# A change to a kernel

A Trainium2 kernel in Tile. Each change is traced through the code before it is run; then its result is given, and at the end why.

## The inputs

From the reference program:

~~~python
D_MODEL = 1024
BATCH = 1
SEQ = 256
DEPTH = 2
N_MEM = 256
N_MIXERS = 2
D_MIX = D_MODEL
XA_HEADS = 4
XA_HEAD_DIM = D_MODEL // 16
D_XA = XA_HEADS * XA_HEAD_DIM
D_TOK = D_MIX - D_XA
CONV_WIDTH = 3
ML_HEADS = 4
ML_HEAD_DIM = D_TOK // ML_HEADS
ML_CHUNK = 64
QK_CONV_WIDTH = 4
D_FF = 256 * int(math.ceil(8 * D_MODEL / 3 / 256))
LN_EPS = 1e-5
DEEPNORM_ALPHA = (2.0 * DEPTH) ** 0.25
DEEPNORM_BETA = (8.0 * DEPTH) ** -0.25
N_CONV_LAYERS = (DEPTH + 1) // 2
N_MLSTM_LAYERS = DEPTH // 2
D_IN_CONV = 3 * D_TOK + D_XA
D_IN_MLSTM = 4 * D_TOK + 2 * ML_HEADS + D_XA
kernel_name = "hybrid_shortconv_mlstm_memxattn_macaron_deepnorm"
_drawn_inputs = setup_inputs
def setup_inputs(seed: int = 0) -> dict:
    key = jax.random.key(seed)
    ks = jax.random.split(key, 20)
    nrm = jax.random.normal
    f32 = jnp.float32
    x = nrm(ks[0], (BATCH, SEQ, D_MODEL), f32)
    mem = nrm(ks[1], (BATCH, N_MEM, D_MODEL), f32)
    ln_g = 1.0 + 0.02 * nrm(ks[2], (DEPTH, 3, D_MODEL), f32)
    ln_b = 0.02 * nrm(ks[3], (DEPTH, 3, D_MODEL), f32)
    ffn_w_gate = nrm(ks[4], (DEPTH, 2, D_MODEL, D_FF), f32) * D_MODEL ** -0.5
    ffn_w_up = nrm(ks[5], (DEPTH, 2, D_MODEL, D_FF), f32) * D_MODEL ** -0.5
    ffn_w_down = nrm(ks[6], (DEPTH, 2, D_FF, D_MODEL), f32) * (D_FF ** -0.5 * DEEPNORM_BETA)
    w_kv_mem = nrm(ks[7], (DEPTH, D_MODEL, 2 * D_XA), f32) * D_MODEL ** -0.5
    w_out = nrm(ks[8], (DEPTH, D_MIX, D_MODEL), f32) * (D_MIX ** -0.5 * DEEPNORM_BETA)
    w_in_conv = nrm(ks[9], (N_CONV_LAYERS, D_MODEL, D_IN_CONV), f32) * D_MODEL ** -0.5
    conv_w = nrm(ks[10], (N_CONV_LAYERS, CONV_WIDTH, D_TOK), f32) * CONV_WIDTH ** -0.5
    w_in_mlstm = nrm(ks[11], (N_MLSTM_LAYERS, D_MODEL, D_IN_MLSTM), f32) * D_MODEL ** -0.5
    w_in_mlstm = w_in_mlstm.at[:, :, 4 * D_TOK:4 * D_TOK + 2 * ML_HEADS].multiply(0.1)
    b_i = 0.1 * nrm(ks[12], (N_MLSTM_LAYERS, ML_HEADS), f32)
    b_f = jnp.linspace(3.0, 6.0, ML_HEADS, dtype=f32) + 0.1 * nrm(ks[13], (N_MLSTM_LAYERS, ML_HEADS), f32)
    b_gates = jnp.concatenate([b_i, b_f], -1)
    qk_conv_w = nrm(ks[14], (N_MLSTM_LAYERS, QK_CONV_WIDTH, 2 * D_TOK), f32) * QK_CONV_WIDTH ** -0.5
    head_norm_g = 1.0 + 0.02 * nrm(ks[15], (N_MLSTM_LAYERS, ML_HEADS, ML_HEAD_DIM), f32)
    return {"x": x, "mem": mem, "ln_g": ln_g, "ln_b": ln_b,
            "ffn_w_gate": ffn_w_gate, "ffn_w_up": ffn_w_up, "ffn_w_down": ffn_w_down,
            "w_kv_mem": w_kv_mem, "w_out": w_out,
            "w_in_conv": w_in_conv, "conv_w": conv_w,
            "w_in_mlstm": w_in_mlstm, "b_gates": b_gates,
            "qk_conv_w": qk_conv_w, "head_norm_g": head_norm_g}
def setup_inputs(seed=0):
    import zlib
    import numpy as np
    out = dict(_drawn_inputs(seed))
    spreads = {}
    factors = {}
    for name, (base, spread) in spreads.items():
        noise = np.random.default_rng([zlib.crc32(name.encode()), seed]).standard_normal(out[name].shape)
        drawn = base * np.exp(spread * noise) if base else spread * noise
        out[name] = __import__('jax').numpy.asarray(drawn.astype(out[name].dtype))
    for name, factor in factors.items():
        out[name] = (out[name] * factor).astype(out[name].dtype)
    return out
~~~

## The kernel

This version passes the check below.

~~~python
from contextlib import ExitStack
import concourse.bass as bass
import concourse.tile as tile
from concourse import mybir
from concourse.masks import make_identity
from concourse._compat import with_exitstack
F32 = mybir.dt.float32
F32R = mybir.dt.float32r
AF = mybir.ActivationFunctionType
ALU = mybir.AluOpType
AX = mybir.AxisListType
P = 128
T = 256
D = 1024
KC = D // P
DFF = 2816
NG = DFF // 256
DTOK = 768
DH = 192
NH = 4
ALPHA = 4.0 ** 0.25
EPS = 1e-5
TAIL = 3
SPLIT = 1024
WARM = 16
@with_exitstack
def trunk(ctx: ExitStack, tc: tile.TileContext, d, out):
    nc = tc.nc
    pe, act, dve, pool = nc.tensor, nc.scalar, nc.vector, nc.gpsimd
    consts = ctx.enter_context(tc.tile_pool(name="consts", bufs=1))
    rawp = ctx.enter_context(tc.tile_pool(name="rawp", bufs=3))
    wp = ctx.enter_context(tc.tile_pool(name="wp", bufs=5))
    actp = ctx.enter_context(tc.tile_pool(name="actp", bufs=2))
    hp = ctx.enter_context(tc.tile_pool(name="hp", bufs=5))
    zp = ctx.enter_context(tc.tile_pool(name="zp", bufs=2))
    lnp = ctx.enter_context(tc.tile_pool(name="lnp", bufs=1))
    tp = ctx.enter_context(tc.tile_pool(name="tp", bufs=8))
    sp = ctx.enter_context(tc.tile_pool(name="sp", bufs=3))
    psy = ctx.enter_context(tc.tile_pool(name="psy", bufs=4, space=bass.MemoryType.PSUM))
    psm = ctx.enter_context(tc.tile_pool(name="psm", bufs=4, space=bass.MemoryType.PSUM))
    def ybank(name):
        return psy.tile([P, 512], F32, tag="y", name=name)
    def mbank(name):
        return psm.tile([P, 512], F32, tag="mm", name=name)
    def tmp(name):
        return tp.tile([P, 512], F32, tag="t", name=name)
    pieces = []
    def downs_after(g, xs):
        if g < max(xs, 1) or g > NG - TAIL:
            return []
        return list(range(g)) if g == xs else [g - 1]
    def ffn_pieces(l, j, xs):
        for g in range(NG):
            for kh in range(2):
                pieces.append((("gu", l, j, g, kh), d["wgu"][l, j, g, kh], 2048))
            for q in downs_after(g, xs):
                pieces.append((("wd", l, j, q), d["wd"][l, j, q], 2048))
        for g in range(NG - TAIL, NG):
            pieces.append((("wd", l, j, g), d["wd"][l, j, g], 2048))
    ffn_pieces(0, 0, 0)
    pieces.append((("mem",), d["memT"], 2048))
    for q in range(4):
        pieces.append((("kv", q), d["wkv"][q], 2048))
    for i in range(10):
        pieces.append((("wc", i), d["wconv"][i], 2048))
    for i in range(4):
        pieces.append((("wo", 0, i), d["wout"][0, i], 2048))
    ffn_pieces(0, 1, 2)
    ffn_pieces(1, 0, 2)
    for i in range(4):
        pieces.append((("wop", i), d["wop"][i], 1552))
    order = [("wm", 0), ("wv", 0, 0), ("wv", 0, 1)] + [("wm", i) for i in (1, 4, 2, 5, 3, 6)]
    for key in order + [("wv", 1, 0), ("wv", 1, 1)]:
        src = d["wm"][key[1]] if key[0] == "wm" else d["wv"][key[1], key[2]]
        pieces.append((key, src, 2048 if key[0] == "wm" else 1536))
    for i in range(4):
        pieces.append((("wo", 1, i), d["wout"][1, i], 2048))
    ffn_pieces(1, 1, 2)
    state = {"next": 0, "used": 0}
    made = {}
    def split(raw, h, l):
        act.activation(h, raw, AF.Copy)
        dve.tensor_sub(l, raw, h.bitcast(F32))
    def new_act(name):
        return actp.tile([P, KC, 2, T], F32R, tag="a", name=name)
    def split_act(raw, a, k0, n):
        split(raw.rearrange("p (k t) -> p k t", k=n), a[:, k0:k0 + n, 0], a[:, k0:k0 + n, 1])
    def trace_piece(first=False):
        n = state["next"]
        if n >= len(pieces):
            return
        key, src, width = pieces[n]
        raw = rawp.tile([P, 2048], F32, tag="raw", name=f"raw{n}")
        state["next"] = n + 1
        if key == ("mem",):
            nc.sync.dma_start(raw, src)
            made[key] = new_act("memT")
            for q in range(2):
                split_act(raw[:, 1024 * q:1024 * q + 1024], made[key], 4 * q, 4)
            return
        h = wp.tile([P, 2048], F32R, tag="wh", name=f"wh{n}")
        l = wp.tile([P, 2048], F32R, tag="wl", name=f"wl{n}")
        made[key] = (h, l)
        if first:
            return raw, src, h, l
        if n >= 6:
            nc.sync.dma_start(raw[:, :width], src)
        for c in range(0, width, SPLIT):
            s = slice(c, min(c + SPLIT, width))
            if n < 6:
                nc.sync.dma_start(raw[:, s], src[:, s])
            split(raw[:, s], h[:, s], l[:, s])
    def get(*key):
        while state["next"] < len(pieces) and state["next"] <= state["used"] + 1:
            trace_piece()
        assert pieces[state["used"]][0] == key, (pieces[state["used"]][0], key)
        state["used"] += 1
        return made.pop(key)
    warm = consts.tile([P, 256], F32R, name="warm")
    dve.memset(warm.bitcast(F32), 0.0)
    act.activation(warm[:, :1], warm[:, :1].bitcast(F32), AF.Silu)
    wb = mbank("warm")
    for _ in range(WARM):
        pe.matmul(wb[:, :256], warm[:, :P], warm, start=True, stop=True)
    x_raw = [zp.tile([P, D], F32, tag="z", name=f"xraw{q}") for q in range(2)]
    x0 = new_act("x0")
    first = [trace_piece(first=True) for _ in range(2)]
    for k in range(KC):
        xr = x_raw[k // 4][:, (k % 4) * T:(k % 4) * T + T]
        nc.sync.dma_start(xr, d["xT"][:, k * T:(k + 1) * T])
        raw, src, h, l = first[k // 4]
        s = slice((k % 4) * 512, (k % 4) * 512 + 512)
        nc.sync.dma_start(raw[:, s], src[:, s])
        split_act(xr, x0, k, 1)
        split(raw[:, s], h[:, s], l[:, s])
    cur = {"x": x0}
    ident = consts.tile([P, P], F32, name="ident")
    make_identity(nc, ident)
    xnat = consts.tile([P, 2, D], F32, name="xnat")
    cw = consts.tile([P, 6, 3], F32, name="cw")
    qcw = consts.tile([P, 12, 4], F32, name="qcw")
    bg = consts.tile([P, 8], F32, name="bg")
    mhalf = consts.tile([P, NH], F32, name="mhalf")
    pool.memset(mhalf, -0.5)
    def mm3(o, a, b, start, stop):
        ah, al = a
        bh, bl = b
        pe.matmul(o, ah, bh, start=start, stop=False)
        pe.matmul(o, ah, bl, start=False, stop=False)
        pe.matmul(o, al, bh, start=False, stop=stop)
    def mmw(bank, w, a, start, stop):
        pe.matmul(bank, w[0], a.rearrange("p c t -> p (c t)"), start=start, stop=False)
        pe.matmul(bank[:, :T], w[1], a[:, 0], start=False, stop=stop)
    def comb(o, bank):
        act.activation(o, bank[:, T:], AF.Copy)
        dve.tensor_add(o, o, bank[:, :T])
    def tsl(t):
        return slice(t * P, (t + 1) * P)
    def xpart(k, t):
        return cur["x"][:, k, 0, tsl(t)], cur["x"][:, k, 1, tsl(t)]
    def load_ln(i):
        gb = lnp.tile([P, 2, D], F32, tag="gb", name=f"gb{i}")
        nc.sync.dma_start(gb, bass.AP(tensor=d["lngb"].tensor, offset=d["lngb"].offset + i * 2 * D,
                                      ap=[[0, P], [1, 2 * D]]))
        return gb
    def rstd_of(var, n, name):
        v = sp.tile([P, n], F32, tag="ve", name=name + "v")
        dve.tensor_scalar(v, var, EPS, None, op0=ALU.add)
        r = sp.tile([P, n], F32, tag="rs", name=name + "r")
        pool.tensor_tensor(r, v, mhalf[:, :n], op=ALU.pow)
        return r
    lns = {}
    def ln_half(i, t, h, y):
        if h == 0:
            lns[i, t] = (zp.tile([P, D], F32, tag="z", name=f"z{i}_{t}"),
                         sp.tile([P, 2, 6], F32, tag="st", name=f"st{i}_{t}"))
        z, st = lns[i, t]
        s = slice(512 * h, 512 * h + 512)
        dve.scalar_tensor_tensor(z[:, s], xnat[:, t, s], ALPHA, y, op0=ALU.mult, op1=ALU.add)
        dve.bn_stats(st[:, h, :], z[:, s])
    def ln_finish(i, t, gb, nx):
        z, st = lns.pop((i, t))
        mv = sp.tile([P, 2], F32, tag="mv", name=f"mv{i}_{t}")
        dve.bn_aggr(mv, st)
        r = rstd_of(mv[:, 1:2], 1, f"ln{i}_{t}")
        for h in range(2):
            s = slice(512 * h, 512 * h + 512)
            dve.scalar_tensor_tensor(z[:, s], z[:, s], mv[:, 0:1], gb[:, 0, s],
                                     op0=ALU.subtract, op1=ALU.mult)
            dve.scalar_tensor_tensor(xnat[:, t, s], z[:, s], r, gb[:, 1, s],
                                     op0=ALU.mult, op1=ALU.add)
            if nx is None:
                (nc.sync if h == 0 else nc.scalar).dma_start(out[tsl(t), s], xnat[:, t, s])
        def transposes():
            for h in range(2):
                b = mbank(f"xt{i}_{t}_{h}")
                for c in range(4):
                    k = 4 * h + c
                    pe.transpose(b[:, c * P:(c + 1) * P], xnat[:, t, k * P:(k + 1) * P], ident)
                to_parts(nx, 4 * h, 4, t, b)
        return transposes
    def norm_both(i, gb, nx, tail):
        tr = None
        for t in range(2):
            tail(t)
            tr = ln_finish(i, t, gb, nx)
            if t == 0 and nx is not None:
                tr()
        cur["x"], cur["pending"] = nx, tr
    def pending():
        cur.pop("pending")()
    def to_parts(a, k0, n, t, bank):
        bv = bank[:, :n * P].rearrange("p (c t) -> p c t", c=n)
        hh = a[:, k0:k0 + n, 0, tsl(t)]
        act.activation(hh, bv, AF.Copy)
        dve.tensor_sub(a[:, k0:k0 + n, 1, tsl(t)], bv, hh.bitcast(F32))
    def ffn(l, j, xs_groups, i, last=False):
        hT = {}
        y = {}
        def new_h(g):
            hT[g] = hp.tile([P, 2, 2, T], F32R, tag="h", name=f"h{l}{j}_{g}")
        def gu_ws(g, outer=False):
            w = [get("gu", l, j, g, 0), get("gu", l, j, g, 1)]
            new_h(g)
            banks = {}
            def mm(fc, m, k):
                if k == 0:
                    bank = ybank if outer and g == 0 else mbank
                    banks[fc, m] = bank(f"gu{l}{j}_{g}_{fc}{m}")
                c0 = (k % 4) * 512 + m * 256 + fc * P
                wk = w[k // 4]
                mmw(banks[fc, m], (wk[0][:, c0:c0 + P], wk[1][:, c0:c0 + P]), cur["x"][:, k],
                    k == 0, k == KC - 1)
            if outer:
                for k in range(KC):
                    for fc in range(2):
                        for m in range(2):
                            mm(fc, m, k)
            for fc in range(2):
                t_ = tmp(f"s{l}{j}_{g}_{fc}")
                for m in range(2):
                    if not outer:
                        for k in range(KC):
                            mm(fc, m, k)
                    comb(t_[:, m * 256:(m + 1) * 256], banks[fc, m])
                    if m == 0:
                        act.activation(t_[:, :256], t_[:, :256], AF.Silu)
                dve.scalar_tensor_tensor(t_[:, 256:], t_[:, :256], 0.5, t_[:, 256:],
                                         op0=ALU.mult, op1=ALU.mult)
                hh = hT[g][:, 0, fc, :]
                act.activation(hh, t_[:, 256:], AF.Copy)
                dve.tensor_sub(hT[g][:, 1, fc, :], t_[:, 256:], hh.bitcast(F32))
        xsw = {}
        def gu_xs(g, t, mid=None):
            if t == 0:
                xsw[g] = [get("gu", l, j, g, 0), get("gu", l, j, g, 1)]
                new_h(g)
            w = xsw[g]
            b = mbank(f"gx{l}{j}_{g}_{t}")
            for k in range(KC):
                wk = w[k // 4]
                s = slice((k % 4) * 512, (k % 4) * 512 + 512)
                mm3(b, xpart(k, t), (wk[0][:, s], wk[1][:, s]), k == 0, k == KC - 1)
                if k == 5 and mid:
                    mid()
            t_ = tmp(f"sx{l}{j}_{g}_{t}")
            act.activation(t_[:, :256], b[:, :256], AF.Silu)
            dve.scalar_tensor_tensor(t_[:, 256:], t_[:, :256], 0.5, b[:, 256:],
                                     op0=ALU.mult, op1=ALU.mult)
            def rest():
                hx(g, t, t_)
            return rest
        def hx(g, t, t_):
            tb = mbank(f"hx{l}{j}_{g}_{t}")
            for fc in range(2):
                pe.transpose(tb[:, fc * P:(fc + 1) * P], t_[:, 256 + fc * P:256 + (fc + 1) * P], ident)
            tv = tb[:, :256].rearrange("p (c t) -> p c t", c=2)
            hh = hT[g][:, 0, :, tsl(t)]
            act.activation(hh, tv, AF.Copy)
            dve.tensor_sub(hT[g][:, 1, :, tsl(t)], tv, hh.bitcast(F32))
        def down(g, t, hs, w):
            for fc in range(2):
                a = (hT[g][:, 0, fc, tsl(t)], hT[g][:, 1, fc, tsl(t)])
                for h in hs:
                    if (t, h) not in y:
                        y[t, h] = ybank(f"y{l}{j}_{t}{h}")
                    s = slice(fc * D + 512 * h, fc * D + 512 * h + 512)
                    mm3(y[t, h], a, (w[0][:, s], w[1][:, s]), g == 0 and fc == 0,
                        g == NG - 1 and fc == 1)
        late = []
        for t in range(2):
            for g in range(xs_groups):
                late.append(gu_xs(g, t, pending if (t, g) == (0, xs_groups - 1) else None))
                if len(late) > 1:
                    late.pop(0)()
        for g in range(NG):
            if g == 2:
                if i == 0:
                    late_loads()
                gb = load_ln(i)
            if g >= xs_groups:
                gu_ws(g, outer=(l, j) == (0, 0) and g < 2)
                while late:
                    late.pop(0)()
            for q in downs_after(g, xs_groups):
                w = get("wd", l, j, q)
                for t in range(2):
                    down(q, t, (0, 1), w)
        nx = None if last else new_act(f"x{i}")
        ws = {g: get("wd", l, j, g) for g in range(NG - TAIL, NG)}
        def tail(t):
            for h in range(2):
                for g in range(NG - TAIL, NG):
                    down(g, t, (h,), ws[g])
                ln_half(i, t, h, y[t, h])
        norm_both(i, gb, nx, tail)
    kvs = {}
    def mem_kv(mem):
        w = [get("kv", q) for q in range(4)]
        for l in range(2):
            kvs[l] = (consts.tile([P, 2, T], F32, name=f"kT{l}"), consts.tile([P, 2, T], F32, name=f"vm{l}"))
        for c in range(4):
            b = mbank(f"kb{c}")
            for k in range(KC):
                s = slice((k % 2) * D + c * P, (k % 2) * D + (c + 1) * P)
                wk = w[k // 2]
                mmw(b, (wk[0][:, s], wk[1][:, s]), mem[:, k], k == 0, k == KC - 1)
            comb(kvs[c // 2][0][:, c % 2], b)
        pending()
        for c in range(2):
            b = mbank(f"vb{c}")
            for k in range(KC):
                s = slice((k % 2) * D + 512, (k % 2) * D + 1024)
                wk = w[k // 2]
                mm3(b, (mem[:, k, 0, tsl(c)], mem[:, k, 1, tsl(c)]), (wk[0][:, s], wk[1][:, s]),
                    k == 0, k == KC - 1)
            for l in range(2):
                act.activation(kvs[l][1][:, c], b[:, l * 256:(l + 1) * 256], AF.Copy)
    def proj_direct(w, name, use, mid=None):
        b = mbank(name)
        for c in range(2):
            if c and mid:
                mid()
            o = b[:, c * T:(c + 1) * T]
            for k in range(KC):
                s = slice(k * 256 + c * P, k * 256 + (c + 1) * P)
                a = cur["x"][:, k]
                pe.matmul(o, w[0][:, s], a[:, 0], start=k == 0, stop=False)
                pe.matmul(o, w[0][:, s], a[:, 1], start=False, stop=False)
                pe.matmul(o, w[1][:, s], a[:, 0], start=False, stop=k == KC - 1)
            use(c, o)
    def proj_ws(w, name, use, mid=None):
        for c in range(2):
            if c and mid:
                mid()
            b = mbank(f"{name}_{c}")
            for k in range(KC):
                s = slice(k * 256 + c * P, k * 256 + (c + 1) * P)
                mmw(b, (w[0][:, s], w[1][:, s]), cur["x"][:, k], k == 0, k == KC - 1)
            use(c, b)
    def proj_to(o, w, name):
        proj_ws(w, name, lambda c, b: comb(o[:, c * T:(c + 1) * T], b))
    class Xattn:
        def __init__(self, l, w, mix, mid=None):
            self.l, self.mix = l, mix
            self.kT, self.v = kvs[l]
            self.qT = tmp(f"xqT{l}")
            self.p = {}
            def use(c, b):
                o = self.qT[:, c * T:(c + 1) * T]
                act.activation(o, b[:, T:], AF.Copy, scale=0.125)
                dve.scalar_tensor_tensor(o, b[:, :T], 0.125, o, op0=ALU.mult, op1=ALU.add)
            proj_ws(w, f"xq{l}", use, mid)
        def scores(self, c):
            sc = [ybank(f"sc{self.l}_{c}{e}") for e in range(2)]
            for t in range(2):
                for e in range(2):
                    r = slice(64 * e, 64 * e + 64)
                    pe.matmul(sc[e][:, t * 256:(t + 1) * 256],
                              self.qT[r, c * 256 + t * P:c * 256 + (t + 1) * P],
                              self.kT[r, c, :], start=True, stop=True)
            for e in range(2):
                n = f"{self.l}_{c}{e}"
                b = sc[e]
                nm = sp.tile([P, 2], F32, tag="nm", name="nm" + n)
                dve.tensor_reduce(nm, b.rearrange("p (t m) -> p t m", t=2), axis=AX.X, op=ALU.max,
                                  negate=True)
                p = tmp("p" + n)
                sm = sp.tile([P, 2], F32, tag="sm", name="sm" + n)
                for t in range(2):
                    act.activation(p[:, t * 256:(t + 1) * 256], b[:, t * 256:(t + 1) * 256], AF.Exp,
                                   bias=nm[:, t:t + 1], accum_out=sm[:, t:t + 1])
                ri = sp.tile([P, 2], F32, tag="ri", name="ri" + n)
                dve.reciprocal(ri, sm)
                for t in range(2):
                    dve.tensor_scalar_mul(p[:, t * 256:(t + 1) * 256], p[:, t * 256:(t + 1) * 256],
                                          ri[:, t:t + 1])
                self.p[c, e] = p
        def turn(self, c):
            for e in range(2):
                n = f"{self.l}_{c}{e}"
                p = self.p[c, e]
                tb = mbank("pT" + n)
                for mc in range(2):
                    for t in range(2):
                        pe.transpose(tb[:, mc * 256 + t * P:mc * 256 + (t + 1) * P],
                                     p[:, t * 256 + mc * P:t * 256 + (mc + 1) * P], ident)
                act.activation(p, tb, AF.Copy)
        def values(self, c):
            ob = ybank(f"xo{self.l}_{c}")
            for e in range(2):
                p = self.p.pop((c, e))
                h0 = (2 * c + e) * 64
                for mc in range(2):
                    pe.matmul(ob[64 * e:64 * e + 64, :256], self.v[:, mc, h0:h0 + 64],
                              p[:, mc * 256:(mc + 1) * 256], start=mc == 0, stop=mc == 1)
            hh = self.mix[:, 6 + c, 0]
            act.activation(hh, ob[:, :256], AF.Copy)
            dve.tensor_sub(self.mix[:, 6 + c, 1], ob[:, :256], hh.bitcast(F32))
    ORDER = [6, 7, 0, 1, 2, 3, 4, 5]
    class OutProj:
        def __init__(self, l, mix, i):
            self.l, self.mix, self.i = l, mix, i
            self.y, self.ws = {}, {}
        def part(self, q, t, hs):
            w = self.ws[q]
            for c in range(2):
                k = ORDER[2 * q + c]
                for h in hs:
                    if (t, h) not in self.y:
                        self.y[t, h] = ybank(f"yo{self.l}_{t}{h}")
                    s = slice(c * D + 512 * h, c * D + 512 * h + 512)
                    mm3(self.y[t, h], (self.mix[:, k, 0, tsl(t)], self.mix[:, k, 1, tsl(t)]),
                        (w[0][:, s], w[1][:, s]), q == 0 and c == 0, q == 3 and c == 1)
        def head(self, q=0):
            self.ws[q] = get("wo", self.l, q)
            for t in range(2):
                self.part(q, t, (0, 1))
        def rest(self, gb):
            first = len(self.ws)
            for q in range(first, 4):
                self.ws[q] = get("wo", self.l, q)
            nx = new_act(f"x{self.i}")
            def tail(t):
                for h in range(2):
                    for q in range(first, 4):
                        self.part(q, t, (h,))
                    ln_half(self.i, t, h, self.y[t, h])
            norm_both(self.i, gb, nx, tail)
    def conv_mixer(mix, between):
        for i in range(3):
            cg = tmp(f"cgs{i}")
            proj_to(cg, get("wc", 1 + 3 * i), f"cg{i}")
            between[i]()
            tt = tmp(f"ct{i}")
            proj_to(tt, get("wc", 2 + 3 * i), f"cx{i}")
            dve.tensor_mul(tt, cg, tt)
            r = tmp(f"cr{i}")
            for c in range(2):
                o = c * 256
                w = [cw[:, 2 * i + c, q:q + 1] for q in range(3)]
                act.activation(r[:, o:o + 256], tt[:, o:o + 256], AF.Copy, scale=w[2])
                for q, sh in ((0, 2), (1, 1)):
                    dve.scalar_tensor_tensor(r[:, o + sh:o + 256], tt[:, o:o + 256 - sh], w[q],
                                             r[:, o + sh:o + 256], op0=ALU.mult, op1=ALU.add)
            bt = tmp(f"cb{i}")
            proj_to(bt, get("wc", 3 + 3 * i), f"cb{i}")
            dve.tensor_mul(r, r, bt)
            rv = r.rearrange("p (c t) -> p c t", c=2)
            hh = mix[:, 2 * i:2 * i + 2, 0]
            act.activation(hh, rv, AF.Copy)
            dve.tensor_sub(mix[:, 2 * i:2 * i + 2, 1], rv, hh.bitcast(F32))
    lo, hi, al = slice(0, 64), slice(64, 128), slice(0, 128)
    HP = [((0, al), (1, lo)), ((1, hi), (2, al)), ((3, al), (4, lo)), ((4, hi), (5, al))]
    def mlstm_mixer(mix, i):
        hnb = rawp.tile([P, 2048], F32, tag="raw", name="hnb")
        nc.sync.dma_start(hnb[:, :DTOK], bass.AP(tensor=d["hng"].tensor, offset=d["hng"].offset,
                                                 ap=[[0, P], [1, DTOK]]))
        w = [get("wop", q) for q in range(4)]
        gn = sp.tile([P, 2, 8], F32, tag="gn", name="gn", bufs=1)
        ogs = None
        for t in range(2):
            banks = [ybank(f"op{t}{h}") for h in range(2)]
            for k in range(KC):
                for h in range(2):
                    n = 392 if h else 384
                    s = slice((k % 2) * 776 + 384 * h, (k % 2) * 776 + 384 * h + n)
                    mm3(banks[h][:, :n], xpart(k, t), (w[k // 2][0][:, s], w[k // 2][1][:, s]),
                        k == 0, k == KC - 1)
                if (t, k) == (0, 6):
                    pending()
            if ogs is None:
                ogt = lnp.tile([P, 2, D], F32, tag="gb", name="og").rearrange("p t c -> p (t c)")
                ogs = [ogt[:, q * DTOK:(q + 1) * DTOK] for q in range(2)]
            dve.tensor_add(gn[:, t], banks[1][:, 384:392], bg)
            for h in range(2):
                act.activation(ogs[t][:, 384 * h:384 * h + 384], banks[h][:, :384], AF.Sigmoid)
            pool.tensor_mul(ogs[t], ogs[t], hnb[:, :DTOK])
        rows = [zp.tile([P, D], F32, tag="z", name=f"rows{q}").rearrange("p (n t) -> p n t", n=4)
                for q in range(2)]
        pool.memset(rows[1][:NH, 2, :], 1.0)
        li, f, e, u = [rows[0][:NH, n, :] for n in range(4)]
        lf, tt, aa, mm_ = [rows[1][:NH, n, :] for n in range(4)]
        decays = rawp.tile([P, 2048], F32, tag="raw", name="decays")
        E = [decays[:, h * 384:(h + 1) * 384] for h in range(4)]
        def gate_rows():
            b = mbank("grows")
            for t in range(2):
                for m in range(2):
                    pe.transpose(b[:NH, m * T + t * P:m * T + (t + 1) * P], gn[:, t, 4 * m:4 * m + 4], ident)
            act.activation(rows[0][:NH, 0:2, :], b[:NH].rearrange("p (m t) -> p m t", m=2), AF.Copy)
            dve.scalar_tensor_tensor(tt, f, -1.0, f, op0=ALU.mult, op1=ALU.min)
            act.activation(e, tt, AF.Exp)
            dve.tensor_scalar(u, e, 1.0, None, op0=ALU.add)
            act.activation(lf, u, AF.Ln)
            dve.scalar_tensor_tensor(e, u, -1.0, e, op0=ALU.add, op1=ALU.subtract)
            dve.reciprocal(u, u)
            dve.tensor_mul(e, e, u)
            dve.scalar_tensor_tensor(tt, f, 0.0, e, op0=ALU.min, op1=ALU.add)
            dve.tensor_sub(lf, tt, lf)
            dve.tensor_tensor_scan(f, aa, lf, 0.0, op0=ALU.mult, op1=ALU.add)
            dve.tensor_sub(aa, li, f)
            dve.tensor_tensor_scan(tt, aa, aa, 0.0, op0=ALU.max, op1=ALU.max)
            dve.tensor_scalar(e, tt, -1.0, None, op0=ALU.mult)
            dve.tensor_sub(mm_, e, f)
        cols = sp.tile([P, 2, 8], F32, tag="cols", name="cols", bufs=1)
        ecol = sp.tile([P, 2, NH], F32, tag="ecol", name="ecol", bufs=1)
        def columns():
            cb = mbank("cols")
            for t in range(2):
                pe.transpose(cb[:, 8 * t:8 * t + NH], aa[:, tsl(t)], ident[:NH, :NH])
                pe.transpose(cb[:, 8 * t + NH:8 * t + 8], mm_[:, tsl(t)], ident[:NH, :NH])
            dve.tensor_copy(cols.rearrange("p t c -> p (t c)"), cb[:, :16])
            act.activation(ecol, cols[:, :, NH:], AF.Exp)
        def decay(h0):
            nb = mbank(f"negm{h0}")
            for h in (h0, h0 + 1):
                o = nb[:, (h - h0) * T:(h - h0) * T + T]
                pe.matmul(o, ident[:NH, h:h + 1].to_broadcast([NH, P]), e, start=True, stop=True)
                Et = E[h]
                for t in range(2):
                    dve.tensor_add(Et[:, 256 * t:256 * t + P], o[:, tsl(t)], mask)
                    act.activation(Et[:, 256 * t:256 * t + P], Et[:, 256 * t:256 * t + P], AF.Exp,
                                   bias=cols[:, t, h:h + 1])
                act.activation(Et[:, P:256], o[:, P:], AF.Exp, bias=cols[:, 0, h:h + 1])
        qk = [hp.tile([P, 2, 2, T], F32, tag="h", name=f"qk{n}") for n in range(3)]
        def qk_piece(which, i, mid=None):
            r = tmp(f"qr{which}{i}")
            def use(c, b):
                o = c * 256
                w = [qcw[:, 6 * which + 2 * i + c, q:q + 1] for q in range(4)]
                act.activation(r[:, o:o + 256], b, AF.Copy, scale=w[3])
                for q, sh in ((0, 3), (1, 2), (2, 1)):
                    dve.scalar_tensor_tensor(r[:, o + sh:o + 256], b[:, :256 - sh], w[q],
                                             r[:, o + sh:o + 256], op0=ALU.mult, op1=ALU.add)
            proj_direct(get("wm", (1 if which else 4) + i), f"qkp{which}{i}", use, mid)
            return lambda: act.activation(qk[i][:, which].rearrange("p c t -> p (c t)"), r, AF.Silu)
        def qkc(c, which, r, s):
            return qk[c // 2][r, which, c % 2, s]
        def mscores(h):
            b = ybank(f"ms{h}")
            for s in range(2):
                o = b[:, 0:256] if s == 0 else b[:, 256:384]
                ts_ = slice(0, 256) if s == 0 else slice(P, 256)
                for n, (c, r) in enumerate(HP[h]):
                    pe.matmul(o, qkc(c, 1, r, tsl(s)), qkc(c, 0, r, ts_), start=n == 0, stop=n == 1)
            dve.scalar_tensor_tensor(E[h][:, :384], b[:, :384], DH ** -0.5, E[h][:, :384],
                                     op0=ALU.mult, op1=ALU.mult)
        hts = {}
        def numer(t, a):
            if a == 0:
                hts[t] = zp.tile([P, DTOK], F32, tag="z", name=f"ht{t}")
            ht = hts[t]
            n = f"{t}{a}"
            r = sp.tile([P, 2], F32, tag="dn", name="dn" + n)
            st = sp.tile([P, 2, 6], F32, tag="hst", name="hst" + n)
            mv = sp.tile([P, 2, 2], F32, tag="hmv", name="hmv" + n)
            b = mbank("num" + n)
            bv = b[:, :386].rearrange("p (a e) -> p a e", a=2)
            for c in range(2):
                h = 2 * a + c
                for s in range(t + 1):
                    lhs = E[h][:, 256:384] if s == 1 else E[h][:, tsl(t)]
                    pe.matmul(bv[:, c, :], lhs, v1[s][:, h, :], start=s == 0, stop=s == t)
            dve.tensor_copy(r, bv[:, :, DH])
            dve.scalar_tensor_tensor(r, r, -1.0, r, op0=ALU.mult, op1=ALU.max)
            dve.tensor_tensor(r, r, ecol[:, t, 2 * a:2 * a + 2], op=ALU.max)
            dve.reciprocal(r, r)
            dve.tensor_tensor(ht[:, 384 * a:384 * a + 384].rearrange("p (a e) -> p a e", a=2),
                              bv[:, :, :DH], r[:, :, None].to_broadcast([P, 2, DH]), op=ALU.mult)
            for c in range(2):
                h = 2 * a + c
                dve.bn_stats(st[:, c, :], ht[:, DH * h:DH * h + DH])
                dve.bn_aggr(mv[:, c, :], st[:, c, :])
            rs = rstd_of(mv[:, :, 1], 2, "hn" + n)
            for c in range(2):
                s = slice(DH * (2 * a + c), DH * (2 * a + c) + DH)
                dve.tensor_scalar(ht[:, s], ht[:, s], mv[:, c, 0:1], rs[:, c:c + 1],
                                  op0=ALU.subtract, op1=ALU.mult)
            s = slice(384 * a, 384 * a + 384)
            dve.tensor_mul(ogs[t][:, s], ogs[t][:, s], ht[:, s])
        v1 = [hp.tile([P, NH, DH + 1], F32, tag="h", name=f"v1_{t}") for t in range(2)]
        for t in range(2):
            pool.memset(v1[t][:, :, DH:], 1.0)
        vw = {}
        def values(h, t):
            if t == 0:
                vw[h] = [get("wv", h, q) for q in range(2)]
            b = ybank(f"v{t}{h}")
            for k in range(KC):
                w = vw[h][k // 4]
                s = slice((k % 4) * 384, (k % 4) * 384 + 384)
                mm3(b[:, :384], xpart(k, t), (w[0][:, s], w[1][:, s]), k == 0, k == KC - 1)
            act.activation(v1[t][:, 2 * h:2 * h + 2, :DH], b[:, :384].rearrange("p (a e) -> p a e", a=2),
                           AF.Copy)
        def tokens(t, h):
            b = mbank(f"tk{t}{h}")
            for c in range(3):
                pe.transpose(b[:, c * P:(c + 1) * P], ogs[t][:, (3 * h + c) * P:(3 * h + c + 1) * P],
                             ident)
            to_parts(mix, 3 * h, 3, t, b)
        xa = Xattn(1, get("wm", 0), mix, gate_rows)
        values(0, 0)
        values(0, 1)
        late = [qk_piece(1, 0, lambda: xa.scores(0))]
        xa.scores(1)
        columns()
        def first():
            decay(0)
        late.append(qk_piece(0, 0, first))
        decay(2)
        for f_ in late:
            f_()
        qk_piece(1, 1)()
        xa.turn(0)
        qk_piece(0, 1, lambda: (xa.values(0), xa.turn(1)))()
        qk_piece(1, 2, lambda: mscores(0))()
        xa.values(1)
        qk_piece(0, 2, lambda: mscores(1))()
        values(1, 0)
        values(1, 1)
        mscores(2)
        mscores(3)
        numer(0, 0)
        numer(1, 0)
        o = OutProj(1, mix, i)
        o.head(0)
        numer(0, 1)
        tokens(0, 0)
        numer(1, 1)
        tokens(1, 0)
        o.head(1)
        tokens(0, 1)
        tokens(1, 1)
        o.rest(load_ln(i))
    def late_loads():
        nc.sync.dma_start(xnat, d["xnat"])
        nc.sync.dma_start(cw, d["cw"])
        nc.sync.dma_start(qcw, d["qcw"])
        nc.sync.dma_start(bg, bass.AP(tensor=d["bg"].tensor, offset=d["bg"].offset, ap=[[0, P], [1, 8]]))
    mask = consts.tile([P, P], F32, name="mask")
    pool.memset(mask, 0.0)
    pool.affine_select(out=mask, in_=mask, pattern=[[1, P]], compare_op=ALU.is_ge, fill=-1e30,
                       base=0, channel_multiplier=-1)
    ffn(0, 0, 0, 0)
    mem = get("mem")
    mem_kv(mem)
    mix = new_act("mix0")
    xa = Xattn(0, get("wc", 0), mix)
    gb = load_ln(1)
    def scores():
        xa.scores(0)
        xa.scores(1)
    def values(c):
        xa.turn(c)
        xa.values(c)
    conv_mixer(mix, [scores, lambda: values(0), lambda: values(1)])
    o = OutProj(0, mix, 1)
    o.head()
    o.rest(gb)
    ffn(0, 1, 2, 2)
    ffn(1, 0, 2, 3)
    mlstm_mixer(new_act("mix1"), 4)
    ffn(1, 1, 2, 5, last=True)
def _layouts(i):
    import numpy as np
    c = np.ascontiguousarray
    a = {}
    def colmajor(w, width):
        n = w.shape[1] // width
        return c(w.reshape(KC, P, n, width).transpose(2, 1, 0, 3).reshape(n, P, KC * width))
    a["xT"] = c(i["x"][0].T.reshape(KC, P, T).transpose(1, 0, 2).reshape(P, KC * T))
    a["memT"] = c(i["mem"][0].T.reshape(KC, P, T).transpose(1, 0, 2).reshape(P, KC * T))
    a["xnat"] = c(i["x"][0].reshape(2, P, D).transpose(1, 0, 2))
    a["lngb"] = c(np.stack([i["ln_g"], i["ln_b"]], axis=2).reshape(6, 2, D))
    g = np.stack([i["ffn_w_gate"], i["ffn_w_up"]], axis=3)
    g = g.reshape(2, 2, 2, 4, P, 2, NG, 256)
    a["wgu"] = c(g.transpose(0, 1, 6, 2, 4, 3, 5, 7).reshape(2, 2, NG, 2, P, 2048))
    a["wd"] = c(i["ffn_w_down"].reshape(2, 2, NG, 2, P, D).transpose(0, 1, 2, 4, 3, 5)
                .reshape(2, 2, NG, P, 2048))
    a["wkv"] = c(i["w_kv_mem"].reshape(2, 4, 2, P, 2, 256).transpose(1, 3, 2, 4, 0, 5).reshape(4, P, 2048))
    a["wout"] = c(i["w_out"].reshape(2, KC, P, D)[:, [6, 7, 0, 1, 2, 3, 4, 5]]
                  .reshape(2, 4, 2, P, D).transpose(0, 1, 3, 2, 4).reshape(2, 4, P, 2048))
    wc = colmajor(i["w_in_conv"][0], 256)
    a["wconv"] = c(wc[[9, 3, 6, 0, 4, 7, 1, 5, 8, 2]])
    wm = i["w_in_mlstm"][0]
    a["wop"] = c(wm[:, 2304:3080].reshape(4, 2, P, 776).transpose(0, 2, 1, 3).reshape(4, P, 1552))
    a["wv"] = c(wm[:, 1536:2304].reshape(2, 4, P, 2, 384).transpose(3, 0, 2, 1, 4).reshape(2, 2, P, 1536))
    qk = colmajor(c(wm[:, :1536]), 256)
    xq = colmajor(c(wm[:, 3080:3336]), 256)
    a["wm"] = c(np.concatenate([xq, qk[3:6], qk[0:3]], axis=0))
    a["cw"] = c(i["conv_w"][0].reshape(3, 6, P).transpose(2, 1, 0))
    a["qcw"] = c(i["qk_conv_w"][0].reshape(4, 12, P).transpose(2, 1, 0))
    a["bg"] = c(i["b_gates"][0].reshape(8))
    a["hng"] = c(i["head_norm_g"][0].reshape(DTOK))
    return a
def kernel(**inputs):
    import numpy as np
    import concourse.bacc as bacc
    from concourse.bass_utils import run_bass_kernel_spmd
    arrays = _layouts({k: np.asarray(v) for k, v in inputs.items()})
    nc = bacc.Bacc("TRN2", target_bir_lowering=False, num_devices=1)
    d = {k: nc.dram_tensor(f"in_{k}", v.shape, mybir.dt.from_np(v.dtype), kind="ExternalInput").ap()
         for k, v in arrays.items()}
    out = nc.dram_tensor("out", (T, D), F32, kind="ExternalOutput").ap()
    with tile.TileContext(nc) as tc:
        trunk(tc, d, out)
    r = run_bass_kernel_spmd(nc, [{f"in_{k}": v for k, v in arrays.items()}], core_ids=[0])
    return r.results[0]["out"].reshape(1, T, D)
~~~

## The check

Each version is built for the chip and then run in the instruction-level simulator with its race detector on. The run must end, and the outputs must be finite and agree with the reference within bounds. A version can fail by a data race, a semaphore race, a deadlock, NaN or inf, wrong values, a read of memory that it has not written, or a refusal by the build. The simulator fills memory that was never written with NaN and refuses most reads of bytes that still belong to an earlier tile. Tile gives a tile its slot at its first write; tiles of one tag take their slots in the order in which the code first writes them, while other ready work may be reordered; a deadlock over slots is found when the kernel is built.

## Change 1, to the kernel above

~~~diff
--- before.py
+++ after.py
@@ -69,8 +69,9 @@
     ffn_pieces(1, 0, 2)
     for i in range(4):
         pieces.append((("wop", i), d["wop"][i], 1552))
-    order = [("wm", 0), ("wv", 0, 0), ("wv", 0, 1)] + [("wm", i) for i in (1, 4, 2, 5, 3, 6)]
-    for key in order + [("wv", 1, 0), ("wv", 1, 1)]:
+    order = [("wm", 0), ("wv", 0, 0), ("wv", 0, 1)] + [("wm", i) for i in (1, 4, 2, 5)]
+    order += [("wv", 1, 0), ("wv", 1, 1), ("wm", 3), ("wm", 6)]
+    for key in order:
         src = d["wm"][key[1]] if key[0] == "wm" else d["wv"][key[1], key[2]]
         pieces.append((key, src, 2048 if key[0] == "wm" else 1536))
     for i in range(4):
@@ -148,9 +149,10 @@
         pe.matmul(o, ah, bh, start=start, stop=False)
         pe.matmul(o, ah, bl, start=False, stop=False)
         pe.matmul(o, al, bh, start=False, stop=stop)
-    def mmw(bank, w, a, start, stop):
-        pe.matmul(bank, w[0], a.rearrange("p c t -> p (c t)"), start=start, stop=False)
-        pe.matmul(bank[:, :T], w[1], a[:, 0], start=False, stop=stop)
+    def mmw(bank, w, a, k):
+        for part in ((0, 1), (1, 0))[k % 2]:
+            o, b = (bank[:, :T], a[:, 0]) if part else (bank, a.rearrange("p c t -> p (c t)"))
+            pe.matmul(o, w[part], b, start=(k, part) == (0, 0), stop=(k, part) == (KC - 1, 0))
     def comb(o, bank):
         act.activation(o, bank[:, T:], AF.Copy)
         dve.tensor_add(o, o, bank[:, :T])
@@ -229,8 +231,7 @@
                     banks[fc, m] = bank(f"gu{l}{j}_{g}_{fc}{m}")
                 c0 = (k % 4) * 512 + m * 256 + fc * P
                 wk = w[k // 4]
-                mmw(banks[fc, m], (wk[0][:, c0:c0 + P], wk[1][:, c0:c0 + P]), cur["x"][:, k],
-                    k == 0, k == KC - 1)
+                mmw(banks[fc, m], (wk[0][:, c0:c0 + P], wk[1][:, c0:c0 + P]), cur["x"][:, k], k)
             if outer:
                 for k in range(KC):
                     for fc in range(2):
@@ -324,7 +325,7 @@
             for k in range(KC):
                 s = slice((k % 2) * D + c * P, (k % 2) * D + (c + 1) * P)
                 wk = w[k // 2]
-                mmw(b, (wk[0][:, s], wk[1][:, s]), mem[:, k], k == 0, k == KC - 1)
+                mmw(b, (wk[0][:, s], wk[1][:, s]), mem[:, k], k)
             comb(kvs[c // 2][0][:, c % 2], b)
         pending()
         for c in range(2):
@@ -337,11 +338,10 @@
             for l in range(2):
                 act.activation(kvs[l][1][:, c], b[:, l * 256:(l + 1) * 256], AF.Copy)
     def proj_direct(w, name, use, mid=None):
-        b = mbank(name)
         for c in range(2):
             if c and mid:
                 mid()
-            o = b[:, c * T:(c + 1) * T]
+            o = mbank(f"{name}_{c}")[:, :T]
             for k in range(KC):
                 s = slice(k * 256 + c * P, k * 256 + (c + 1) * P)
                 a = cur["x"][:, k]
@@ -356,7 +356,7 @@
             b = mbank(f"{name}_{c}")
             for k in range(KC):
                 s = slice(k * 256 + c * P, k * 256 + (c + 1) * P)
-                mmw(b, (w[0][:, s], w[1][:, s]), cur["x"][:, k], k == 0, k == KC - 1)
+                mmw(b, (w[0][:, s], w[1][:, s]), cur["x"][:, k], k)
             use(c, b)
     def proj_to(o, w, name):
         proj_ws(w, name, lambda c, b: comb(o[:, c * T:(c + 1) * T], b))
@@ -514,10 +514,10 @@
             dve.tensor_scalar(u, e, 1.0, None, op0=ALU.add)
             act.activation(lf, u, AF.Ln)
             dve.scalar_tensor_tensor(e, u, -1.0, e, op0=ALU.add, op1=ALU.subtract)
-            dve.reciprocal(u, u)
+            act.activation(u, lf, AF.Exp, scale=-1.0)
+            dve.scalar_tensor_tensor(tt, f, 0.0, lf, op0=ALU.min, op1=ALU.subtract)
             dve.tensor_mul(e, e, u)
-            dve.scalar_tensor_tensor(tt, f, 0.0, e, op0=ALU.min, op1=ALU.add)
-            dve.tensor_sub(lf, tt, lf)
+            dve.tensor_add(lf, tt, e)
             dve.tensor_tensor_scan(f, aa, lf, 0.0, op0=ALU.mult, op1=ALU.add)
             dve.tensor_sub(aa, li, f)
             dve.tensor_tensor_scan(tt, aa, aa, 0.0, op0=ALU.max, op1=ALU.max)
@@ -542,7 +542,8 @@
                     dve.tensor_add(Et[:, 256 * t:256 * t + P], o[:, tsl(t)], mask)
                     act.activation(Et[:, 256 * t:256 * t + P], Et[:, 256 * t:256 * t + P], AF.Exp,
                                    bias=cols[:, t, h:h + 1])
-                act.activation(Et[:, P:256], o[:, P:], AF.Exp, bias=cols[:, 0, h:h + 1])
+                last = act.activation(Et[:, P:256], o[:, P:], AF.Exp, bias=cols[:, 0, h:h + 1])
+            return last.ins
         qk = [hp.tile([P, 2, 2, T], F32, tag="h", name=f"qk{n}") for n in range(3)]
         def qk_piece(which, i, mid=None):
             r = tmp(f"qr{which}{i}")
@@ -558,7 +559,7 @@
         def qkc(c, which, r, s):
             return qk[c // 2][r, which, c % 2, s]
         def mscores(h):
-            b = ybank(f"ms{h}")
+            b = (ybank if h < 2 else mbank)(f"ms{h}")
             for s in range(2):
                 o = b[:, 0:256] if s == 0 else b[:, 256:384]
                 ts_ = slice(0, 256) if s == 0 else slice(P, 256)
@@ -566,13 +567,10 @@
                     pe.matmul(o, qkc(c, 1, r, tsl(s)), qkc(c, 0, r, ts_), start=n == 0, stop=n == 1)
             dve.scalar_tensor_tensor(E[h][:, :384], b[:, :384], DH ** -0.5, E[h][:, :384],
                                      op0=ALU.mult, op1=ALU.mult)
-        hts = {}
         def numer(t, a):
-            if a == 0:
-                hts[t] = zp.tile([P, DTOK], F32, tag="z", name=f"ht{t}")
-            ht = hts[t]
             n = f"{t}{a}"
             r = sp.tile([P, 2], F32, tag="dn", name="dn" + n)
+            v = sp.tile([P, 2], F32, tag="dv", name="dv" + n)
             st = sp.tile([P, 2, 6], F32, tag="hst", name="hst" + n)
             mv = sp.tile([P, 2, 2], F32, tag="hmv", name="hmv" + n)
             b = mbank("num" + n)
@@ -582,23 +580,20 @@
                 for s in range(t + 1):
                     lhs = E[h][:, 256:384] if s == 1 else E[h][:, tsl(t)]
                     pe.matmul(bv[:, c, :], lhs, v1[s][:, h, :], start=s == 0, stop=s == t)
+            for c in range(2):
+                dve.bn_stats(st[:, c, :], bv[:, c, :DH])
+                dve.bn_aggr(mv[:, c, :], st[:, c, :])
             dve.tensor_copy(r, bv[:, :, DH])
             dve.scalar_tensor_tensor(r, r, -1.0, r, op0=ALU.mult, op1=ALU.max)
             dve.tensor_tensor(r, r, ecol[:, t, 2 * a:2 * a + 2], op=ALU.max)
-            dve.reciprocal(r, r)
-            dve.tensor_tensor(ht[:, 384 * a:384 * a + 384].rearrange("p (a e) -> p a e", a=2),
-                              bv[:, :, :DH], r[:, :, None].to_broadcast([P, 2, DH]), op=ALU.mult)
+            dve.scalar_tensor_tensor(v, r, EPS, r, op0=ALU.mult, op1=ALU.mult)
+            dve.tensor_add(v, v, mv[:, :, 1])
+            pool.tensor_tensor(r, v, mhalf[:, :2], op=ALU.pow)
             for c in range(2):
-                h = 2 * a + c
-                dve.bn_stats(st[:, c, :], ht[:, DH * h:DH * h + DH])
-                dve.bn_aggr(mv[:, c, :], st[:, c, :])
-            rs = rstd_of(mv[:, :, 1], 2, "hn" + n)
-            for c in range(2):
-                s = slice(DH * (2 * a + c), DH * (2 * a + c) + DH)
-                dve.tensor_scalar(ht[:, s], ht[:, s], mv[:, c, 0:1], rs[:, c:c + 1],
-                                  op0=ALU.subtract, op1=ALU.mult)
-            s = slice(384 * a, 384 * a + 384)
-            dve.tensor_mul(ogs[t][:, s], ogs[t][:, s], ht[:, s])
+                o = ogs[t][:, DH * (2 * a + c):DH * (2 * a + c) + DH]
+                dve.scalar_tensor_tensor(o, bv[:, c, :DH], mv[:, c, 0:1], o,
+                                         op0=ALU.subtract, op1=ALU.mult)
+                act.activation(o, o, AF.Copy, scale=r[:, c:c + 1])
         v1 = [hp.tile([P, NH, DH + 1], F32, tag="h", name=f"v1_{t}") for t in range(2)]
         for t in range(2):
             pool.memset(v1[t][:, :, DH:], 1.0)
@@ -622,34 +617,34 @@
         xa = Xattn(1, get("wm", 0), mix, gate_rows)
         values(0, 0)
         values(0, 1)
-        late = [qk_piece(1, 0, lambda: xa.scores(0))]
+        k0 = qk_piece(1, 0, lambda: xa.scores(0))
         xa.scores(1)
         columns()
-        def first():
-            decay(0)
-        late.append(qk_piece(0, 0, first))
-        decay(2)
-        for f_ in late:
-            f_()
-        qk_piece(1, 1)()
-        xa.turn(0)
-        qk_piece(0, 1, lambda: (xa.values(0), xa.turn(1)))()
-        qk_piece(1, 2, lambda: mscores(0))()
+        q0 = qk_piece(0, 0, lambda: decay(0))
+        with tc.issue_after(decay(2)):
+            k0()
+            q0()
+        k1 = qk_piece(1, 1, lambda: xa.turn(0))
+        k1()
+        mscores(0)
+        qk_piece(0, 1, lambda: xa.values(0))()
+        xa.turn(1)
+        values(1, 0)
         xa.values(1)
-        qk_piece(0, 2, lambda: mscores(1))()
-        values(1, 0)
+        mscores(1)
         values(1, 1)
+        numer(0, 0)
+        qk_piece(1, 2, lambda: numer(1, 0))()
+        qk_piece(0, 2)()
+        o = OutProj(1, mix, i)
+        tokens(0, 0)
+        tokens(1, 0)
+        o.head(0)
         mscores(2)
         mscores(3)
-        numer(0, 0)
-        numer(1, 0)
-        o = OutProj(1, mix, i)
-        o.head(0)
+        o.head(1)
         numer(0, 1)
-        tokens(0, 0)
         numer(1, 1)
-        tokens(1, 0)
-        o.head(1)
         tokens(0, 1)
         tokens(1, 1)
         o.rest(load_ln(i))
~~~

### Trace

1. The hunks, in order.
- Piece order: `("wv",1,0)` and `("wv",1,1)` move ahead of `("wm",3)` and `("wm",6)`. Touches tags raw, wh, wl.
- `mmw` takes `k`, alternates its two parts, and derives start and stop itself. The callers in gu, `mem_kv` and `proj_ws` change.
- `proj_direct`: one `mm` bank per `c` in place of one shared bank.
- `gate_rows`: the reciprocal becomes `Exp` of `-lf`, and the final sum is regrouped.
- `decay` returns `last.ins`.
- `mscores`: heads 2 and 3 use `mm` banks.
- `numer`: no `ht` tile, a new `dv` tag, statistics taken from PSUM, last scale on ScalarE.
- The mixer schedule is reordered and `tc.issue_after` is added.

2. Piece order. Gets in trace order are `wm 0`, then `wv 0 0` and `wv 0 1` (both at `values(0,0)`), `qk_piece(1,0)` 1, `(0,0)` 4, `(1,1)` 2, `(0,1)` 5, `values(1,0)` for `wv 1 0` and `wv 1 1`, `qk_piece(1,2)` 3, `(0,2)` 6, then `wo 1 0`. This equals the list, so `assert pieces[state["used"]][0] == key` holds. `get` traces at most one piece ahead. At `wv 1 1`, `wm 3` is traced while the two `wv` are held, which is three of five slots. `values(1,1)` reads them with only `xa.values(1)` and `mscores(1)` between, and neither gets a piece. `decays` keeps one raw slot and the pieces cycle through the others; every piece's readers are its splits.

3. `mmw`, k=0: parts (0,1). Part 0 writes 512 columns with start true, then part 1 adds to 256 columns with `w[1]` and `a[:, 0]`. k=1: part 1 first, start false, adding where the bits are already set, then part 0. k=4 is like k=0 without start. k=7: (1,0), and the last matmul is part 0 with stop true. Does any accumulation reach columns whose bit is clear? No: the k=0 part 0 matmul covers the whole bank. Each weight still meets its own operand. In the outer form, four separate banks each receive k=0 to 7 in order. `mmw` has three call sites and all pass `k`. Closed.

4. `proj_direct`: `o = mbank(f"{name}_{c}")[:, :T]`. For c=0 the eight k's run and `use(0, o)` traces the readers. Then `mid` runs, then c=1 opens its bank. No projection bank is held open across `mid`, so `numer(1,0)` or `turn(0)` inside it finds banks whose readers are all traced. `use` reads `b[:, :256 - sh]`, which lies within 256 columns.

5. `gate_rows`. After the unchanged lines, lf = ln(u) and e = (u-1)-e. Old result: min(f,0) + e/u - ln u. New: `u` = exp(-lf) = 1/u, `tt` = min(f,0) - lf, `e` = e·u, lf = tt + e. The result is the same. `u` multiplies only a rounding correction, so the error of `Exp` there is negligible. Does the ScalarE write of `u` overtake VectorE's read in `(e, u, -1.0, e)`? Tile tracks that write-after-read. `aa` is still 1.0 from the memset for the scan.

6. `numer` algebra. Old: ht = n/r, then (ht-mean)·(var+EPS)^-0.5. Multiplying through by r gives (n-μ)·(V+EPS·r²)^-0.5. New: `v` = (r·EPS)·r, plus `mv[:, :, 1]`, then pow with `mhalf[:, :2]` = -0.5. With c=0 the mean is `mv[:,0,0:1]`, and the scale is `r[:,0:1]`, which the pool pow wrote before ScalarE reads it. Here r ≥ `ecol` > 0, so `v` > 0 and pow gives no NaN. The gate product keeps `hnb`, already multiplied into `ogs`.

7. `numer` operands. `bn_stats` reads 192 contiguous fp32 from PSUM on VectorE. `scalar_tensor_tensor(o, bv[...], mv, o)` has one PSUM tensor input and one SBUF input, inside the PSUM page's limit of one. The pool op takes `v`, `mhalf` and `r`, all SBUF. `act.activation(o, o, AF.Copy, scale=r[:, c:c+1])` has the form that `conv_mixer` uses with `scale=w[2]`. VectorE is the only reader of the PSUM bank. The two groups in the bank run one after another, so the second start clears bits of a finished group, not data.

8. Space. Counted with rounding to 32 bytes per partition: consts 18784 (warm 1024, ident 512, xnat 8192, cw 96, qcw 192, bg 32, mhalf 32, kT and vm 8192, mask 512), raw 24576, wh and wl 81920, a 32768, h 20480, z 8192, gb 8192, t 16384, which is 211296. In sp, the old tags in three copies are 1152 (ten tags, two of 64 bytes), and gn, cols and ecol are 160. `dv` adds 96. The total is 212704 against about 212,800 (about 208 KiB). It fits with about 100 bytes left. This is tight, but the old total was 212608 and the growth is one small tag.

9. `mscores` inputs. Head 0 reads chunks 0 and 1, in `qk[0]`, both halves written by `k0()` and `q0()` earlier. Head 1 reads chunks 1 and 2, in `qk[0]` and `qk[1]`. `k1()` and `qk_piece(0,1)()` precede `mscores(1)`. Heads 2 and 3 read `qk[1]` and `qk[2]`, after `qk_piece(1,2)()` and `qk_piece(0,2)()`. Is each E written before? `decay(0)` and `decay(2)` both precede `mscores(0)`.

10. Reads in `numer`. `numer(0,0)` and `(1,0)` use E[0], E[1] after `mscores(0)` and `(1)`, with `v1` heads 0 and 1 from `values(0,·)` and the ones column from the memset. `numer(·,1)` needs heads 2 and 3: `values(1,0)`, `values(1,1)`, `mscores(2)` and `(3)` all precede. E[2] is not used earlier.

11. Xattn and output. `turn(0)` sits in the mid of `qk_piece(1,1)`, after `scores(0)`. `values(0)` follows, then `turn(1)` and `values(1)`, so mix chunks 6 and 7 exist before `head(0)`. `tokens(0,0)` and `(1,0)` write chunks 0 to 2 from `ogs` columns 0:384, after `numer(0,0)` and `(1,0)`. `head(1)` reads `ORDER[2:4]` = 0 and 1, so both are filled. `rest` has first = 2 and reads chunks 2 to 5. Chunks 3 to 5 come from `tokens(·,1)` after `numer(·,1)`.

12. Does a y bank get asked for after `head(0)` takes all four? After it come `mscores(2)`, `mscores(3)`, `numer` and `tokens`. `(ybank if h < 2 else mbank)` sends both mscores to `mm`, and the others use `mm` as well. The y banks are freed by `ln_half` in `rest`. The `mm` tiles each have their readers traced before the next is opened. No cycle.

13. Other slots. Tag t: qT, qr10, four p, and qr00 make seven of eight, and qT is released after `scores(1)`. Then qr11 fits. Tag h: v1 two and qk three make five, as before. Tag z: rows, then the LN tiles; `ht` is gone, which frees pressure. Tag gb: `ogt` ends with `tokens(1,1)`, traced before `load_ln(i)`.

14. `issue_after(decay(2))`: the block traces two ScalarE Silu instructions, each given an edge to the last Exp of head 3. Can that Exp depend on a Silu? It needs `nb`, `cols`, `e` and its raw slot. None comes from `qk`. The Silu's inputs are tmp tiles, not banks, so nothing the Exp needs is held by them. The edges point backwards, so no cycle arises. Whether the returned object carries `.ins` is not shown in the printed lines.

15. Weighing. No fault was found. The riskiest new access is the y and `mm` bank use after `head(0)`, closed by the `mbank` choice in `mscores` for h ≥ 2. Next come the about 100 bytes left in SBUF and the `.ins` attribute, both builder matters. The forecast is that the outputs agree with the reference and the run ends.

Verdict before the run: it passes the check (chance of passing: 88 in 100).

### Result

The version passed the check.

## Why change 1 passed

A near version deadlocked:

~~~text
DeadlockException: Deadlock detected!
Tile gb4_6815 (needed by I-6816, InstDMACopy from kernel.py::165) is waiting for a slot of tag 'gb' of pool 'lnp' (bufs=1); all of that tag's slots are held by og_5805.
Tile ms2_6715 (needed by I-6716, InstMatmult from kernel.py::567) is waiting for a slot of tag 'y' of pool 'psy' (bufs=4); all of that tag's slots are held by yo1_00_6687, yo1_01_6691, yo1_10_6701, yo1_11_6705.
Tile wh140_6974 (needed by I-6977, InstActivation from kernel.py::83) is waiting for a slot of tag 'wh' of pool 'wp' (bufs=5); all of that tag's slots are held by wh135_6728, wh136_6818, wh137_6826, wh138_6929, wh139_6937.
[cut]
~~~

From that version to this one:

~~~diff
--- before.py
+++ after.py
@@ -560,5 +560,5 @@
             return qk[c // 2][r, which, c % 2, s]
         def mscores(h):
-            b = ybank(f"ms{h}")
+            b = (ybank if h < 2 else mbank)(f"ms{h}")
             for s in range(2):
                 o = b[:, 0:256] if s == 0 else b[:, 256:384]
~~~

After `o.head(0)` the four `y` banks are full: `part` opens `yo1_00`, `yo1_01`, `yo1_10` and `yo1_11`. They are freed only by `ln_half` inside `o.rest`. This change moves `mscores(2)` and `mscores(3)` behind `o.head(0)`. The line that keeps this legal is `b = (ybank if h < 2 else mbank)(f"ms{h}")`: heads 2 and 3 take `mm` banks, whose readers `mscores`, `numer` and `tokens` trace before the next one opens.

The near version differs only there, with `ybank`, and its message shows the cycle. `ms2` waits for tag `y`, held by the four `yo1` banks. Those need `part` on mix chunks 3 to 5, which `tokens(·,1)` writes after `numer(·,1)`, and that needs `mscores(2)` and `mscores(3)`. The `gb4` wait on `og` and the `wh140` wait follow from the same stop: `og` is last read by `tokens(·,1)`, and the held weight pieces have readers that are blocked.

In the kernel before the change both calls stood ahead of `o.head(0)`, so `y` banks were still free. The deciding rule, that a tile waits for a free slot of its tag, comes from the check's text and the message.

The trace in hindsight. The forecast was right, and step 12 decided it: it asks whether a `y` bank is requested after `head(0)` and closes on the `mbank` choice, the exact line whose absence deadlocked the near version. The sums in step 8 recount to 212704 bytes, with about 100 left of about 212,800. The pass settles the two doubts of step 15, the SBUF space and the object that carries `.ins`; step 14 had left the latter open as resting on unprinted builder code. How the chip itself would behave is not run.

To carry over. When a change moves a tile request behind code that holds every slot of its tag, check whether those slots' release depends on the moved work, and if so leave the request ahead of that code or see that it finds a free slot, for instance from another tag, as here.
